# A change to a kernel

A Trainium2 kernel in Tile for eight cores. Each change is traced through the code before it is run; then its result is given, and at the end why.

## The inputs

From the reference program:

~~~python
D_MODEL = 1024
BATCH = 1
SEQ = 512
DEPTH = 2
N_MIXERS = 2
SB_HEADS = 16
SB_HEAD_DIM = D_MODEL // SB_HEADS
Q_BLOCK = 128
HG_EXPAND = 128
HG_HEADS = D_MODEL // HG_EXPAND
HG_KEY_DIM = HG_EXPAND
HG_VAL_DIM = D_MODEL // HG_HEADS
HG_CHUNK = 64
D_FF = 4 * D_MODEL
N_SB = (DEPTH + N_MIXERS - 1) // N_MIXERS
N_HG = DEPTH // N_MIXERS
EPS = 1e-6
CHUNK = 64
CONV_K = 4
GLA_HEADS = 4
GLA_DK = 64
GLA_DV = 128
GLA_QK = GLA_HEADS * GLA_DK
GLA_WIDTH = GLA_HEADS * GLA_DV
GLA_GATE_RANK = 16
GLA_GATE_TEMP = 16.0
DIFF_HEADS = 4
DIFF_DH = 64
DIFF_DV = 2 * DIFF_DH
DIFF_QK = DIFF_HEADS * 2 * DIFF_DH
DIFF_WIDTH = DIFF_HEADS * DIFF_DV
MIX_WIDTH = GLA_WIDTH + DIFF_WIDTH
GLA_CONV_WIDTH = 2 * GLA_QK + GLA_WIDTH
SPLIT_SIZES = (GLA_QK, GLA_QK, GLA_WIDTH, GLA_GATE_RANK, GLA_WIDTH,
               DIFF_QK, DIFF_QK, DIFF_WIDTH, DIFF_WIDTH)
IN_WIDTH = 2 * GLA_QK + 2 * GLA_WIDTH + GLA_GATE_RANK + 2 * DIFF_QK + 2 * DIFF_WIDTH
_drawn_inputs = setup_float32
def setup_float32(seed=0):
    out = dict(first_inputs(seed))
    for name, value in second_inputs(seed + 1).items():
        if name != "x":
            out[name + "_2"] = value
    return out
def setup_float32(seed=0):
    import zlib
    import numpy as np
    out = dict(_drawn_inputs(seed))
    spreads = {}
    factors = {'norm_gains': 2.988,
     'sb_q_gain': 8.0,
     'sb_k_gain': 8.0,
     'hg_norm_gain': 8.0,
     'b_ada_2': 3.701,
     'norm_g_2': 8.0,
     'w_gk_2': 3.286,
     'b_gk_2': 8.0,
     'gla_norm_g_2': 8.0,
     'qn_g_2': 8.0,
     'kn_g_2': 8.0,
     'lam_q1_2': 8.0,
     'lam_k1_2': 8.0,
     'lam_q2_2': 6.952,
     'lam_k2_2': 8.0,
     'diff_norm_g_2': 8.0}
    for name, (base, spread) in spreads.items():
        noise = np.random.default_rng([zlib.crc32(name.encode()), seed]).standard_normal(out[name].shape)
        drawn = base * np.exp(spread * noise) if base else spread * noise
        out[name] = __import__('jax').numpy.asarray(drawn.astype(out[name].dtype))
    for name, factor in factors.items():
        out[name] = (out[name] * factor).astype(out[name].dtype)
    return out
def setup_inputs():
    return {k: jnp.asarray(v).astype(jnp.bfloat16) for k, v in setup_float32(0).items()}
~~~

## The kernel

This version passes the check below. Parts that the changes do not touch are left out, as marked.

~~~python
import math
import numpy as np
import concourse.bass as bass
from concourse import mybir
AF = mybir.ActivationFunctionType
OP = mybir.AluOpType
F32 = mybir.dt.float32
BF = mybir.dt.bfloat16
HF = mybir.dt.float16
GROUPS = [list(range(8))]
EIGHT = ("core_a", "core_b", "hbm")
EPS = 1e-6
# ... lines 13 to 33 left out
class _View:
    def __init__(self, t, shape):
        n = int(np.prod(shape[1:]))
        ap = t[0 : shape[0], 0:n]
        if len(shape) == 3:
            ap = ap.rearrange("p (a b) -> p a b", b=shape[2])
        elif len(shape) == 4:
            ap = ap.rearrange("p (a b c) -> p a b c", b=shape[2], c=shape[3])
        self.ap = ap
    def __getitem__(self, k):
        return self.ap[k]
class _InOrder:
    def __init__(self, tc, eng):
        self.tc, self.eng, self.on = tc, eng, False
# ... lines 48 to 53 left out
def kernel(tc, ins, outs):
    nc = tc.nc
    V, A, G = nc.vector, nc.scalar, nc.gpsimd
    T = _InOrder(tc, nc.tensor)
    from contextlib import ExitStack
    with ExitStack() as es:
        const = es.enter_context(tc.tile_pool(name="const", bufs=1))
        wts = es.enter_context(tc.tile_pool(name="wts", bufs=1))
        act = es.enter_context(tc.tile_pool(name="act", bufs=1))
        wk = es.enter_context(tc.tile_pool(name="wk", bufs=2))
        xch = es.enter_context(tc.tile_pool(name="xch", bufs=1))
        psum = es.enter_context(tc.tile_pool(name="psum", bufs=4, space=bass.MemoryType.PSUM))
        psum2 = es.enter_context(tc.tile_pool(name="psum2", bufs=2, space=bass.MemoryType.PSUM))
# ... lines 67 to 70 left out
        def dma(out, in_):
            nc.sync.dma_start(out=out, in_=in_)
# ... lines 73 to 77 left out
        C = {n: cst[:, i, :] for i, n in enumerate(names)}
# ... lines 79 to 98 left out
        V.tensor_copy(identb[:], C["ident"])
        ident32 = const.tile([128, 128], F32, name="ident32")
        V.tensor_copy(ident32[:], C["ident"])
        prmG = const.tile([128, 128], F32, name="prmG")
        prmS = const.tile([128, 128], F32, name="prmS")
        eps = const.tile([128, 1], F32, name="eps")
# ... lines 105 to 110 left out
        for hf in range(2):
# ... lines 112 to 116 left out
        def load_w1(layer, src=None):
# ... lines 118 to 122 left out
        def load_w2(layer, src=None):
            t = wts.tile([128, 4, 1024], BF, name=f"w2_{layer}", tag="w2", bufs=2)
# ... lines 125 to 152 left out
        def transpose_rows(dst, rows):
            uid[0] += 1
            pt = psum2.tile([128, 128], BF, name=f"ptr{uid[0]}", tag="tp")
            T.transpose(pt[:], rows[:], identb[:])
            V.tensor_copy(dst[:], pt[:])
        def prm(i, n=128):
            return prmA[0:n, i : i + 1]
        def act_(out, in_, func, **kw):
            A.activation(out=out, in_=in_, func=func, **kw)
        uid = [0]
        def tmp(shape, dt, tag, bufs=2):
            uid[0] += 1
            name = f"{tag}_{uid[0]}"
            size = int(np.prod(shape[1:]))
            if tag not in OWN and 128 <= size <= 512:
                tag, bufs, shape1 = ("gf", 9, [128, 512]) if dt == F32 else ("gb", 12, [128, 512])
                t = wk.tile(shape1, dt, name=name, tag=tag, bufs=bufs)
                return _View(t, shape)
            return wk.tile(shape, dt, name=name, tag=tag, bufs=bufs)
        def mm_ps(shape=(128, 512)):
            uid[0] += 1
            return psum.tile(list(shape), F32, name=f"mm{uid[0]}", tag="mm")
        def acc_ps(shape=(128, 512)):
            uid[0] += 1
            return pacc.tile(list(shape), F32, name=f"acc{uid[0]}", tag="acc")
# ... lines 178 to 182 left out
        def gather(out, in_):
            exchange(out, in_, repeat="R p f -> S p R f")
        def a2a(out, in_):
            exchange(out, in_, rearrange="R p S f -> S p R f")
        def norm_transpose(x, scale, shift=None, lo=False):
            uid[0] += 1
            pt = psum2.tile([128, 4, 2, 64], F32, name=f"tp{uid[0]}", tag="tp")
            for j in range(4):
                T.transpose(pt[:, j].rearrange("p h t -> p (h t)"), x[:, j * 128 : j * 128 + 128], ident32[:])
            junk = tmp([128, 512], BF, "junk")
            ss = tmp([128, 1], F32, "ss")
            act_(junk[:], x[:], AF.Square, accum_out=ss[:])
            dss = tmp([128, 64], F32, "dss")
            V.tensor_scalar(out=dss[:], in0=pair32[:, 0:64], scalar1=ss[:], scalar2=None, op0=OP.mult)
            pp = mm_ps((128, 64))
            T.matmul(pp[:], lhsT=ones32[:], rhs=dss[:], start=True, stop=True)
            rb = tmp([128, 64], F32, "rb")
            act_(rb[:], pp[:], AF.Ln, scale=1.0 / 1024, bias=eps[:])
# ... lines 201 to 209 stand in the diff
                return ht
            V.tensor_tensor(out=hm[:], in0=hm[:], in1=rbc, op=OP.mult)
            sbc = shift.unsqueeze(2).to_broadcast([128, 8, 64])
            V.tensor_tensor(out=ht[:, 0], in0=hm[:], in1=sbc, op=OP.add)
            V.tensor_tensor(out=hm[:], in0=hm[:], in1=ht[:, 0], op=OP.subtract)
            V.tensor_tensor(out=ht[:, 1], in0=hm[:], in1=sbc, op=OP.add)
            return ht
        def gather_h(ht, part=0):
            uid[0] += 1
            h = xch.tile([128, 8, 8, 64], HF, name=f"hall{uid[0]}", tag=f"hall{part}", bufs=1)
            exchange(h[:], ht[:, part], repeat="R p k t -> S p k R t")
            return h
        def proj_T(h, w, m=128, low=None):
            ps = mm_ps()
            hs = [h] if low is None else [h, low]
            for hh in hs:
                for k in range(8):
                    T.matmul(ps[0:m, :], lhsT=w(k), rhs=hh[:, k, :, :], start=hh is h and k == 0, stop=hh is hs[-1] and k == 7)
            return ps
        def proj_tok(h, w, n):
            ps = mm_ps((128, 4, n))
            for i in range(4):
                for k in range(8):
                    T.matmul(ps[:, i, :], lhsT=h[:, k, 2 * i : 2 * i + 2, :].rearrange("p r t -> p (r t)"), rhs=w(k), start=k == 0, stop=k == 7)
            return ps
        def sigmoid(src, n, cols, tag, both=False):
            e = tmp([n, cols], F32, tag + "e")
            V.tensor_scalar(out=e[:], in0=src, scalar1=-44.0, scalar2=None, op0=OP.max)
            act_(e[:], e[:], AF.Exp, scale=-1.0)
            t = tmp([n, cols], F32, tag + "t") if both else e
            act_(t[:], e[:], AF.Ln, bias=one[0:n, :])
            act_(t[:], t[:], AF.Exp, scale=-1.0)
            return t, e
        def silu(src, n, cols, out, tag):
            t = sigmoid(src, n, cols, tag)[0]
            V.tensor_tensor(out=out, in0=t[:], in1=src, op=OP.mult)
        def warm(src, n):
            ps = mm_ps()
            for _ in range(n):
                T.matmul(ps[:], lhsT=C["ident"], rhs=src, start=True, stop=True)
        def headnorm(ps, gain, width, out, n=128, lhs=None, low=None):
            sq = tmp([n, 512], BF if low is None else HF, "sq")
            pre = 1.0 if low is None else 0.125
            act_(sq[:], ps, AF.Square, scale=pre)
            sp = mm_ps()
            T.matmul(sp[0:n, :], lhsT=lhs, rhs=sq[:], start=True, stop=True)
            r = tmp([n, 512], F32, "hn")
            act_(r[:], sp[0:n, :], AF.Ln, scale=1.0 / (width * pre * pre), bias=eps[0:n, :])
            act_(r[:], r[:], AF.Exp, scale=-0.5)
            if low is None:
                V.scalar_tensor_tensor(out=out, in0=ps, scalar=gain, in1=r[:], op0=OP.mult, op1=OP.mult)
                return
            V.scalar_tensor_tensor(out=r[:], in0=ps, scalar=gain, in1=r[:], op0=OP.mult, op1=OP.mult)
            A.copy(out, r[:])
            V.tensor_tensor(out=low, in0=r[:], in1=out, op=OP.subtract)
# ... lines 265 to 279 left out
        def new_x(x, y):
            uid[0] += 1
            xn = act.tile([128, 512], F32, name=f"x{uid[0]}", tag="x", bufs=2)
            V.tensor_tensor(out=xn[:], in0=x[:], in1=y[:], op=OP.add)
            return xn
        def out_proj(oT, wo):
            uid[0] += 1
            r = xch.tile([128, 8, 64], HF, name=f"or{uid[0]}", tag="orecv", bufs=2)
            a2a(r[:], oT[:].rearrange("p (s t) -> p s t", s=8))
            warm(oT[:], 3)
            return down([(r[:, k, :], lambda hf, k=k: wo[:, k, hf * 512 : hf * 512 + 512]) for k in range(8)])
        def mlp(x, layer, w1, w2, after=None):
            ht = norm_transpose(x, prmG[:, (layer * 2 + 1) * 8 : (layer * 2 + 1) * 8 + 8])
            h = gather_h(ht)
            warm(ht[:, 0], 9)
            if after:
                after(h[:, 0, 0, :])
            ats = []
            for c in range(4):
                ps = proj_T(h, lambda k, c=c: w1[:, k, c * 128 : c * 128 + 128])
                rl = tmp([128, 512], F32, "rl")
                act_(rl[:], ps[:], AF.Relu)
                at = tmp([128, 512], HF, "at")
# ... lines 303 to 329 stand in the diff
        ssx = const.tile([128, 4], F32, name="ssx")
        for i in range(4):
            uid[0] += 1
            pt = psum2.tile([128, 8, 128], BF, name=f"xtp{i}", tag="tp")
            for k in range(8):
                T.transpose(pt[:, k, :], xf[:, i, k * 128 : k * 128 + 128], identb[:])
            if i % 2:
                A.copy(xT[:, :, i * 128 : i * 128 + 128], pt[:])
            else:
                V.tensor_copy(xT[:, :, i * 128 : i * 128 + 128], pt[:])
        wg = wts.tile([128, 2, 8, 256], BF, name="wg", tag="w2", bufs=2)
        wv = wts.tile([128, 8, 128], HF, name="wv", tag="w1", bufs=2)
        for s in range(2):
            for k in range(8):
                c = slice(s * 128, s * 128 + 128)
                if s == 0:
                    act_(wg[:, 0, k, c], wqkv[:, k, s, :], AF.Copy, scale=prmG[:, k : k + 1])
                else:
                    V.tensor_scalar(out=wg[:, 0, k, c], in0=wqkv[:, k, s, :], scalar1=prmG[:, k : k + 1], scalar2=None, op0=OP.mult)
                V.scalar_tensor_tensor(out=wg[:, 1, k, c], in0=wqkv[:, k, s, :], scalar=prmG[:, k : k + 1], in1=wg[:, 0, k, c], op0=OP.mult, op1=OP.subtract)
# ... lines 350 to 359 left out
        V.tensor_scalar(out=esx[:], in0=ssx[:], scalar1=64 * EPS / 1024, scalar2=64 * EPS * EPS, op0=OP.mult, op1=OP.add)
# ... lines 361 to 364 left out
        V.tensor_copy(blk32[:], C["blk64"])
# ... lines 366 to 378 left out
        T.on = True
        for s in range(2):
            ps = mm_ps()
# ... lines 382 to 385 left out
        T.on = False
        for s, gn in ((0, qg[:]), (1, prmS[:, 1:2])):
            ps = pqk[s]
            sq = tmp([128, 512], F32, "sqx")
            act_(sq[:], ps[:], AF.Square)
            sp = mm_ps()
# ... lines 392 to 403 left out
        (qT, qL), (kT, kL) = qkT
        psv = mm_ps((128, 4, 128))
# ... lines 406 to 408 left out
        vt = tmp([128, 4, 128], HF, "vt", bufs=2)
        for i in range(4):
            act_(vt[:, i, :], psv[:, i, :], AF.Copy, scale=rsx[:, i : i + 1])
        oT = tmp([128, 512], HF, "oT")
        ops = acc_ps()
        st8 = {}
        for hd in range(2):
            hs = slice(hd * 64, hd * 64 + 64)
            for kt in (3, 2, 1, 0):
# ... lines 418 to 422 left out
                T.matmul(z, lhsT=kL[hs, ks], rhs=qT[hs, kt * 128 :], start=False, stop=False)
                T.matmul(z, lhsT=kT[hs, ks], rhs=qL[hs, kt * 128 :], start=False, stop=True)
                a = tmp([128, n], F32, "sba")
                act_(a[:], z, AF.Abs)
                act_(a[:], a[:], AF.Exp, scale=-1.0)
                act_(a[:], a[:], AF.Ln, bias=one[:])
                sp = tmp([128, n], HF, f"sp{kt}", bufs=2)
                V.scalar_tensor_tensor(out=sp[:], in0=z, scalar=0.0, in1=a[:], op0=OP.max, op1=OP.add)
                ls = tmp([128, n], F32, f"sl{kt}", bufs=2)
                V.scalar_tensor_tensor(out=ls[:], in0=z, scalar=0.0, in1=a[:], op0=OP.min, op1=OP.subtract)
                G.tensor_tensor(out=sp[:, 0:128], in0=sp[:, 0:128], in1=C["causal"], op=OP.mult)
                st8[hd, kt] = sp, ls
            for kt in (3, 2, 1, 0):
                n = 512 - kt * 128
                ls = st8[hd, kt][1]
                uid[0] += 1
                Sp = psum2.tile([128, 512], F32, name=f"Sp{uid[0]}", tag="tp")
                for k2 in range(kt, 4):
                    T.matmul(Sp[:, (k2 - kt) * 128 : n], lhsT=C["later"] if k2 == kt else C["ones"], rhs=st8[hd, k2][0][:], start=k2 == kt, stop=k2 == 3)
                V.tensor_tensor(out=ls[:], in0=ls[:], in1=Sp[:, 0:n], op=OP.subtract)
                w = tmp([128, n], HF, "w")
# ... lines 444 to 451 stand in the diff
        for l in range(2):
            s3 = ins["w_ada_2"][l].rearrange("(k p) (s c) -> p s k c", p=128, s=3)
            for s in range(3):
                dma(wada[:, l, s], s3[:, s, :, bass.ds(pid * 128, 128)])
        whg = wts.tile([128, 8, 4, 128], BF, name="whg", tag="win", bufs=2)
        s4 = ins["hg_w_in"][0].rearrange("(k p) (s c) -> p k s c", p=128, s=4)
        def load_whg(src):
            gate([whg[0:1, 0, :, 0]], src)
# ... lines 460 to 465 stand in the diff
        silu(prmA[:, 48:56], 128, 8, cT[:], "c")
        pm = mm_ps((128, 6))
        for l in range(2):
            for s in range(3):
                for k in range(8):
# ... lines 471 to 479 stand in the diff
        dma(wo_hg[:], ins["hg_w_o"][0].rearrange("(k p) c -> p k c", p=128))
        w1_1 = load_w1(1, h[:, 0, 0, :])
        w2_1 = load_w2(1, h[:, 0, 0, :])
        psf = proj_T(h, lambda k: whg[:, k, 1, :])
        kk = tmp([128, 512], F32, "hgk", bufs=1)
        tt, e = sigmoid(psf[:], 128, 512, "hf", both=True)
        V.tensor_tensor(out=kk[:], in0=e[:], in1=tt[:], op=OP.mult)
        psq = proj_T(h, lambda k: whg[:, k, 0, :])
        qq = tmp([128, 512], F32, "hgq", bufs=1)
        silu(psq[:], 128, 512, qq[:], "hf")
        psv = proj_tok(h, lambda k: whg[:, k, 2, :], 128)
        vt = tmp([128, 4, 128], HF, "vt", bufs=2)
        A.copy(vt[:], psv[:])
        ops = acc_ps()
        qbs = [tmp([128, 512], HF, "qT") for i in range(2)]
        kbs = [tmp([128, 512], HF, "kT") for i in range(2)]
        G.memset(qbs[1][:], 0.0)
        G.memset(kbs[1][:], 0.0)
        psg = acc_ps()
        def gate_mm(k):
            T.matmul(psg[:], lhsT=whg[:, k, 3, :], rhs=h[:, k, :, :], start=k == 0, stop=k == 7)
# ... lines 501 to 504 left out
        def hg_scores(qb, kb, mask):
            sp = mm_ps()
# ... lines 507 to 521 left out
        V.tensor_tensor(out=qq[:], in0=qq[:], in1=tt[:], op=OP.mult)
# ... lines 523 to 526 left out
        for i, L in enumerate((1, 2, 4, 8, 16, 32, 64, 128, 256), 1):
# ... lines 528 to 543 left out
            elif L == 64:
                sp = mm_ps((64, 4, 64))
                m = tmp([64, 4, 64], HF, "hgm")
                for u in range(4):
                    T.matmul(sp[:, u, :], lhsT=kb[:, u * 128 : u * 128 + 64], rhs=qb[:, u * 128 + 64 : u * 128 + 128], start=True, stop=True)
                V.tensor_copy(m[:], sp[:])
                for u in range(4):
                    T.matmul(ops[:, u * 128 + 64 : u * 128 + 128], lhsT=vt[0:64, u, :], rhs=m[:, u, :], start=False, stop=False, skip_group_check=True)
            elif L == 128:
                sp = mm_ps()
                m = tmp([128, 512], HF, "hgm")
                for u in range(2):
                    T.matmul(sp[:, u * 128 : u * 128 + 128], lhsT=kb[:, 2 * u * 128 : 2 * u * 128 + 128], rhs=qb[:, (2 * u + 1) * 128 : (2 * u + 2) * 128], start=True, stop=True)
                V.tensor_copy(m[:, 0:256], sp[:, 0:256])
                for u in range(2):
                    T.matmul(ops[:, (2 * u + 1) * 128 : (2 * u + 2) * 128], lhsT=vt[:, 2 * u, :], rhs=m[:, u * 128 : u * 128 + 128], start=False, stop=False, skip_group_check=True)
            else:
                sp = mm_ps()
                m = tmp([128, 512], HF, "hgm")
                for u in range(2):
                    T.matmul(sp[:, u * 256 : u * 256 + 256], lhsT=kb[:, u * 128 : u * 128 + 128], rhs=qb[:, 256:512], start=True, stop=True)
# ... lines 565 to 572 stand in the diff
        V.tensor_tensor(
            out=modT[:], in0=mall[:].rearrange("p k s -> p s k"),
            in1=prmA[:, 56:104].rearrange("p (s k) -> p s k", k=8), op=OP.add)
        scl = []
        for l in range(2):
# ... lines 578 to 587 stand in the diff
            wi = wts.tile([128, 8, 464], BF, name=f"wi{l}", tag="win", bufs=2)
            gate([wi[0:1, 0, 0:464:16]], src)
            off = 0
            for st, wd in (
                (head2 * 64, 64), (head2 * 64 + 256, 64), (pid * 64 + 512, 64), (None, 16),
                (pid * 64 + 1552, 64), (pid * 64 + 2064, 64), (head2 * 128 + 2576, 128),
            ):
                dma(wi[:, :, off : off + wd], win[:, :, 1024:1040] if st is None else win[:, :, bass.ds(st, wd)])
                off += wd
            wgk = wts.tile([128, 64], BF, name=f"wgk{l}")
            dma(wgk[64:80, :], ins["w_gk_2"][l][:, bass.ds(head2 * 64, 64)])
            return wi, wgk
        def load_wz(l, src):
            win = ins["w_in_2"][l].rearrange("(k p) c -> p k c", p=128)
            wz = wts.tile([128, 8, 1024], BF, name=f"wz{l}", tag="wz", bufs=1)
            gate([wz[0:1, 0, 0:1024:512]], src)
            dma(wz[:, :, 0:512], win[:, :, 1040:1552])
            dma(wz[:, :, 512:1024], win[:, :, 3088:3600])
            return wz
        def load_wo2(l, src):
            wo = wts.tile([128, 8, 1024], BF, name=f"wo2_{l}", tag="wo", bufs=1)
# ... lines 609 to 611 left out
        def load_wod(l, src):
            wod = wts.tile([128, 4, 1024], BF, name=f"wod_{l}", tag="w1", bufs=2)
            gate([wod[0:1, 0, 0:1]], src)
            dma(wod[:], ins["w_out_2"][l][512:1024, :].rearrange("(r p) c -> p r c", p=128))
            return wod
        wis = [load_wi(0, hg_h[:, 0, 0, :]), None]
        wzs, wos = [None, None], [None, None]
        def load_mlp1(src):
            wzs[0] = load_wz(0, src)
            wos[0] = load_wo2(0, src)
        x = mlp(x, 1, w1_1, w2_1, load_mlp1)
        lp = const.tile([64, 4], F32, name="lp")
        lv = prmB[0:64, 16:24].rearrange("p (i l) -> p i l", l=2)
        V.tensor_tensor(out=lp[:].rearrange("p (i l) -> p i l", l=2), in0=lv[:, 0::2, :], in1=lv[:, 1::2, :], op=OP.mult)
        pl = mm_ps((128, 4))
        T.matmul(pl[:], lhsT=ones32[0:64, :], rhs=lp[:], start=True, stop=True)
        le = const.tile([128, 4], F32, name="le")
        act_(le[:], pl[:], AF.Exp)
        mlam = const.tile([128, 2], F32, name="mlam")
        V.tensor_tensor(out=mlam[:], in0=le[:, 2:4], in1=le[:, 0:2], op=OP.subtract)
        rst = const.tile([128, 512], F32, name="rst")
# ... lines 633 to 639 stand in the diff
            nlams.append(nlam)
            dqg = const.tile([128, 1], F32, name=f"dqg{l}")
# ... lines 642 to 647 stand in the diff
                V.tensor_scalar(out=dg[:, j, :], in0=C["ident"], scalar1=prmB[:, l * 4 + j : l * 4 + j + 1], scalar2=None, op0=OP.mult)
                V.tensor_scalar(out=dgv[:, j, :], in0=C["ident"][0:64, 0:64], scalar1=prmB[0:64, 8 + l * 4 + j : 9 + l * 4 + j], scalar2=None, op0=OP.mult)
            dgs.append((dg, dgv))
        gates = []
        for l in range(2):
            gb = tmp([128, 8, 64], HF, "gb")
            V.tensor_copy(gb[:], modT[:, l * 3 + 2, :].unsqueeze(2).to_broadcast([128, 8, 64]))
            pg = mm_ps()
            for k in range(8):
                hf, j = k // 4, k % 4
                T.matmul(pg[hf * 64 : hf * 64 + 64, j * 128 : j * 128 + 128], lhsT=gb[:, k, :], rhs=C["ident"], start=True, stop=True)
            gt = const.tile([128, 512], F32, name=f"gate{l}")
            A.copy(gt[:], pg[:])
            gates.append(gt)
        for l in range(2):
            lam_init, nlam = lam_inits[l], nlams[l]
            wi, wgk = wis[l]
            dg, dgv = dgs[l]
# ... lines 666 to 705 stand in the diff
            cs = tmp([128, 512], F32, "cs")
            V.tensor_tensor_scan(cs[64:128, :], rst[64:128, :], lg[64:128, :], 0.0, OP.mult, OP.add)
            csv = cs[64:128, :].rearrange("p (n t) -> p n t", t=64)
            bend = csv[:, :, 63:64]
            aa = tmp([128, 8], F32, "aa")
            act_(aa[64:128, :], bend.rearrange("p n o -> p (n o)"), AF.Exp, scale=1.0 / 16)
            a0 = tmp([64, 8], F32, "a0")
# ... lines 713 to 724 stand in the diff
            V.tensor_tensor(out=kd[64:128, :], in0=gqk[64:128, :], in1=lg[64:128, :], op=OP.mult)
            gvT = tmp([64, 512], HF, "gvT")
# ... lines 727 to 779 stand in the diff
                T.matmul(sp[:, 0:n], lhsT=dhi[0:64, qs], rhs=kT[:, 0:n], start=True, stop=False)
                T.matmul(sp[:, 0:n], lhsT=dlo[0:64, qs], rhs=kT[:, 0:n], start=False, stop=False)
                T.matmul(sp[:, 0:n], lhsT=dhi[0:64, qs], rhs=kL[:, 0:n], start=False, stop=True)
                V.memset(sp[0:64, n - 64 : n], -1e30)
                mx = tmp([128, 1], F32, "mx", bufs=4)
                V.tensor_reduce(out=mx[:], in_=sp[:, 0:n], axis=mybir.AxisListType.X, op=OP.max, negate=True)
                pe = tmp([128, 512], HF, "pe")
                rsum = tmp([128, 1], F32, "rsum", bufs=4)
# ... lines 788 to 818 stand in the diff
            sqv = sq[:].rearrange("p (h j) t -> p j h t", j=2)
            for j in range(2):
                T.matmul(pn[:], lhsT=C["ones"][0:64, 0:64], rhs=sqv[:, j], start=j == 0, stop=j == 1)
# ... lines 822 to 856 stand in the diff
~~~

## The check

Each version is built for the chip and then run in the instruction-level simulator with its race detector on. The run must end, and the outputs must be finite and agree with the reference within bounds. A version can fail by a data race, a semaphore race, a deadlock, NaN or inf, wrong values, a read of memory that it has not written, or a refusal by the build. The simulator fills memory that was never written with NaN and refuses most reads of bytes that still belong to an earlier tile. Tile gives a tile its slot at its first write; tiles of one tag take their slots in the order in which the code first writes them, while other ready work may be reordered; a deadlock over slots is found when the kernel is built.

## Change 1, to the kernel above

~~~diff
--- before.py
+++ after.py
@@ -201,9 +201,9 @@
             act_(rb[:], rb[:], AF.Exp, scale=-0.5)
             rbc = rb[:].unsqueeze(1).to_broadcast([128, 8, 64])
             hm = tmp([128, 8, 64], F32, "hm")
-            V.tensor_tensor(
+            tc.keep_in_program_order(V.tensor_tensor(
                 out=hm[:].rearrange("p (h j) t -> p j h t", h=2), in0=pt[:],
-                in1=scale.rearrange("p (h j) -> p j h", h=2).unsqueeze(3).to_broadcast([128, 4, 2, 64]), op=OP.mult)
+                in1=scale.rearrange("p (h j) -> p j h", h=2).unsqueeze(3).to_broadcast([128, 4, 2, 64]), op=OP.mult))
             ht = tmp([128, 2 if lo else 1, 8, 64], HF, "ht2" if lo else "ht1")
             if not lo:
                 V.tensor_tensor(out=ht[:, 0], in0=hm[:], in1=rbc, op=OP.mult)
@@ -303,27 +303,25 @@
                 V.tensor_tensor(out=at[:], in0=rl[:], in1=ps[:], op=OP.mult)
                 ats.append(at)
             y = acc_ps()
-            rvs = xch.tile([128, 2, 8, 256], HF, name=f"rv{layer}", tag="hall1", bufs=1)
-            for fc in range(2):
-                uid[0] += 1
-                stg = xch.tile([128, 8, 256], HF, name=f"stg{uid[0]}", tag="stg", bufs=2)
-                for s2 in range(4):
-                    ps = mm_ps((128, 2, 256))
-                    for u in range(2):
-                        s = 2 * s2 + u
+            rvs = xch.tile([128, 4096], HF, name=f"rv{layer}", tag="hall1", bufs=1)
+            stgs = xch.tile([128, 4096], HF, name=f"stg{layer}", tag="stg", bufs=1)
+            ev = 0
+            for c0, wd, per in ((0, 384, 1), (384, 128, 4)):
+                stg, rv = (t[:, c0 * 8 : (c0 + wd) * 8].rearrange("p (s c) -> p s c", s=8) for t in (stgs, rvs))
+                for s2 in range(8 // per):
+                    ps = mm_ps((128, per, wd))
+                    for u in range(per):
+                        s = per * s2 + u
                         for c in range(4):
                             for hf in range(2):
-                                c0 = hf * 512 + fc * 256
+                                w0 = hf * 512 + c0
                                 T.matmul(ps[hf * 64 : hf * 64 + 64, u, :], lhsT=ats[c][:, s * 64 : s * 64 + 64],
-                                         rhs=w2[:, c, c0 : c0 + 256], start=c == 0, stop=c == 3)
-                    if s2 % 2:
-                        A.copy(stg[:, 2 * s2 : 2 * s2 + 2, :], ps[:])
-                    else:
-                        V.tensor_copy(stg[:, 2 * s2 : 2 * s2 + 2, :], ps[:])
-                rv = rvs[:, fc]
-                a2a(rv, stg[:])
+                                         rhs=w2[:, c, w0 : w0 + wd], start=c == 0, stop=c == 3)
+                    ev += 1
+                    (A.copy if ev % 2 else V.tensor_copy)(stg[:, per * s2 : per * s2 + per, :], ps[:])
+                a2a(rv, stg)
                 for r in range(8):
-                    T.matmul(y[:, fc * 256 : fc * 256 + 256], lhsT=C["ident"], rhs=rv[:, r, :], start=r == 0, stop=r == 7)
+                    T.matmul(y[:, c0 : c0 + wd], lhsT=C["ident"], rhs=rv[:, r, :], start=r == 0, stop=r == 7)
             return new_x(x, y)
         transpose_rows(prmG, rowsG)
         xT = xch.tile([128, 8, 512], BF, name="xT", tag="hall0", bufs=1)
@@ -444,8 +442,8 @@
                 act_(w[:], ls[:], AF.Exp)
                 G.tensor_tensor(out=w[:, 0:128], in0=w[:, 0:128], in1=C["causal"], op=OP.mult)
                 st8[hd, kt, "w"] = w
-            for kt in range(4):
-                T.matmul(ops[hs, kt * 128 :], lhsT=vt[:, kt, hs], rhs=st8[hd, kt, "w"][:], start=kt == 0, stop=kt == 3)
+            for kt in (3, 2, 1, 0):
+                T.matmul(ops[hs, kt * 128 :], lhsT=vt[:, kt, hs], rhs=st8[hd, kt, "w"][:], start=kt == 3, stop=kt == 0, skip_group_check=True)
         A.copy(oT[:], ops[:])
         x = new_x(x0, out_proj(oT, wo_sb))
         wada = wts.tile([128, 2, 3, 8, 128], BF, name="wada", tag="wz", bufs=1)
@@ -460,6 +458,8 @@
             for s in (1, 0, 2, 3):
                 dma(whg[:, :, s, :], s4[:, :, s, bass.ds(pid * 128, 128)])
         x = mlp(x, 0, w1_0, w2_0, load_whg)
+        ht = norm_transpose(x, prmG[:, 16:24])
+        h = gather_h(ht)
         transpose_rows(prmA, rowsA)
         transpose_rows(prmB, rowsB)
         cT = const.tile([128, 8], HF, name="cT")
@@ -471,9 +471,7 @@
                     T.matmul(pm[:, l * 3 + s : l * 3 + s + 1], lhsT=wada[:, l, s, k, :], rhs=cT[:, k : k + 1], start=k == 0, stop=k == 7)
         mown = const.tile([128, 6], F32, name="mown")
         V.tensor_copy(mown[:], pm[:])
-        ht = norm_transpose(x, prmG[:, 16:24])
-        h = gather_h(ht)
-        warm(ht[:, 0], 9)
+        warm(ht[:, 0], 6)
         hg_h = h
         wo_hg = wts.tile([128, 8, 1024], BF, name="wo_hg", tag="wo", bufs=1)
         gate([wo_hg[0:1, 0, 0:1]], h[:, 0, 0, :])
@@ -565,8 +563,7 @@
                 V.tensor_copy(m[:], sp[:])
                 for u in range(2):
                     T.matmul(ops[:, 256:512], lhsT=vt[:, u, :], rhs=m[:, u * 256 : u * 256 + 256], start=False, stop=u == 1, skip_group_check=True)
-        sg = tmp([128, 512], F32, "sg", bufs=1)
-        V.tensor_copy(sg[:], sigmoid(psg[:], 128, 512, "hf")[0][:])
+        sg = sigmoid(psg[:], 128, 512, "hf")[0]
         mall = const.tile([128, 8, 6], F32, name="mall")
         gather(mall[:], mown[:])
         modT = const.tile([128, 6, 8], F32, name="modT")
@@ -578,10 +575,17 @@
             sc = const.tile([128, 8], F32, name=f"scl{l}")
             V.scalar_tensor_tensor(out=sc[:], in0=modT[:, l * 3 + 1, :], scalar=1.0, in1=prmA[:, 32 + l * 8 : 40 + l * 8], op0=OP.add, op1=OP.mult)
             scl.append(sc)
-        on = tmp([128, 512], F32, "on")
-        headnorm(ops[:], prm(104), 128, on[:], lhs=C["ones"])
+        sq = tmp([128, 512], BF, "sq")
+        act_(sq[:], ops[:], AF.Square)
+        sp = mm_ps()
+        T.matmul(sp[:], lhsT=C["ones"], rhs=sq[:], start=True, stop=True)
+        og = tmp([128, 512], F32, "og")
+        V.scalar_tensor_tensor(out=og[:], in0=ops[:], scalar=prm(104), in1=sg[:], op0=OP.mult, op1=OP.mult)
+        r = tmp([128, 512], F32, "hn")
+        act_(r[:], sp[:], AF.Ln, scale=1.0 / 128, bias=eps[:])
+        act_(r[:], r[:], AF.Exp, scale=-0.5)
         oT = tmp([128, 512], HF, "oT")
-        V.tensor_tensor(out=oT[:], in0=on[:], in1=sg[:], op=OP.mult)
+        V.tensor_tensor(out=oT[:], in0=og[:], in1=r[:], op=OP.mult)
         x = new_x(x, out_proj(oT, wo_hg))
         def load_wi(l, src):
             win = ins["w_in_2"][l].rearrange("(k p) c -> p k c", p=128)
@@ -633,7 +637,7 @@
         V.memset(rst[64:128, :], 1.0)
         V.memset(rst[64:128, 0:512:64], 0.0)
         lam_inits = [0.8 - 0.6 * math.exp(-0.3 * l) for l in range(2)]
-        nlams, dqgs, dgs = [], [], []
+        nlams, dqgs, dgs, gdls = [], [], [], []
         for l in range(2):
             nlam = const.tile([128, 1], F32, name=f"nlam{l}")
             V.tensor_scalar(out=nlam[:], in0=mlam[:, l : l + 1], scalar1=-lam_inits[l], scalar2=None, op0=OP.add)
@@ -642,6 +646,9 @@
             V.tensor_copy(dqg[:], prm(111 + l))
             V.tensor_scalar(out=dqg[0:64, :], in0=prm(111 + l, 64), scalar1=0.125, scalar2=None, op0=OP.mult)
             dqgs.append(dqg)
+            gdl = const.tile([128, 1], F32, name=f"gdl{l}")
+            V.tensor_scalar(out=gdl[:], in0=prm(109 + l), scalar1=1.0 - lam_inits[l], scalar2=None, op0=OP.mult)
+            gdls.append(gdl)
             dg = const.tile([128, 4, 128], HF, name=f"dg{l}")
             dgv = const.tile([64, 4, 64], HF, name=f"dgv{l}")
             for j in range(4):
@@ -666,40 +673,57 @@
             ht = norm_transpose(x, scl[l][:], shift=modT[:, l * 3, :], lo=True)
             h = gather_h(ht)
             hl = gather_h(ht, 1)
+            T.on = True
             wz = wzs[l]
             zg = _View(tmp([128, 512], F32, "hgT", bufs=1), [64, 8, 64])
             zd = tmp([128, 4, 64], F32, "zd", bufs=1)
-            pz = mm_ps()
+            uid[0] += 1
+            pz = psum2.tile([128, 512], F32, name=f"pz{uid[0]}", tag="tp")
             for m in range(8):
                 for k in range(8):
                     T.matmul(pz[0:64, m * 64 : m * 64 + 64], lhsT=wz[:, k, m * 64 : m * 64 + 64], rhs=ht[:, 0, k, :], start=k == 0, stop=k == 7)
-            silu(pz[0:64, :], 64, 512, zg[:].rearrange("p m t -> p (m t)"), "zz")
-            zgv = zg[:].rearrange("p (h j) t -> p j h t", j=2)
-            for j in range(2):
-                V.tensor_scalar(out=zgv[:, j], in0=zgv[:, j], scalar1=prm((107, 117)[j] + l, 64), scalar2=None, op0=OP.mult)
-            pz = mm_ps((128, 256))
+            pz2 = psum2.tile([128, 256], F32, name=f"pzd{uid[0]}", tag="tp")
             for m in range(4):
                 for k in range(8):
-                    T.matmul(pz[:, m * 64 : m * 64 + 64], lhsT=wz[:, k, 512 + m * 128 : 640 + m * 128], rhs=ht[:, 0, k, :], start=k == 0, stop=k == 7)
-            silu(pz[:], 128, 256, zd[:].rearrange("p m t -> p (m t)"), "zy")
-            V.tensor_scalar(out=zd[:], in0=zd[:], scalar1=prm(109 + l), scalar2=1.0 - lam_init, op0=OP.mult, op1=OP.mult)
+                    T.matmul(pz2[:, m * 64 : m * 64 + 64], lhsT=wz[:, k, 512 + m * 128 : 640 + m * 128], rhs=ht[:, 0, k, :], start=k == 0, stop=k == 7)
+            zgv = zg[:].rearrange("p (h j) t -> p j h t", j=2)
+            sz = sigmoid(pz[0:64, :], 64, 512, "zz")[0]
+            sz2 = sigmoid(pz2[:], 128, 256, "zy")[0]
+            ups = proj_T(h, lambda k: wi[:, k, 128:208], 80)
+            uv = tmp([64, 515], HF, "uv", bufs=1)
+            V.memset(uv[:, 0:3], 0.0)
+            glr = tmp([128, 512], HF, "glr")
+            V.tensor_copy(glr[64:80, :], ups[64:80, :])
+            A.copy(uv[:, 3:515], ups[0:64, :])
             ups = proj_T(h, lambda k: wi[:, k, 0:128])
             uqk = tmp([128, 515], HF, "uqk", bufs=1)
             V.memset(uqk[:, 0:3], 0.0)
             V.tensor_copy(uqk[:, 3:515], ups[:])
-            ups = proj_T(h, lambda k: wi[:, k, 128:208], 80)
-            uv = tmp([64, 515], HF, "uv", bufs=1)
-            V.memset(uv[:, 0:3], 0.0)
-            A.copy(uv[:, 3:515], ups[0:64, :])
-            glr = tmp([128, 512], HF, "glr")
-            V.tensor_copy(glr[64:80, :], ups[64:80, :])
             pk = mm_ps()
             T.matmul(pk[64:128, :], lhsT=wgk[64:80, :], rhs=glr[64:80, :], start=True, stop=True)
+            psd = mm_ps()
+            for k in range(8):
+                T.matmul(psd[:], lhsT=wi[:, k, 208:336], rhs=h[:, k, :, :], start=k == 0, stop=False)
+            for k in range(8):
+                T.matmul(psd[:], lhsT=wi[:, k, 208:336], rhs=hl[:, k, :, :], start=False, stop=k == 7)
+            cq = mm_ps()
+            for j in range(4):
+                T.matmul(cq[:], lhsT=dg[:, j, :], rhs=uqk[:, j : j + 512], start=j == 0, stop=j == 3)
+            cv = mm_ps()
+            for j in range(4):
+                T.matmul(cv[0:64, :], lhsT=dgv[:, j, :], rhs=uv[:, j : j + 512], start=j == 0, stop=j == 3)
+            psv = acc_ps((128, 4, 128))
+            for i in range(4):
+                for k in range(8):
+                    T.matmul(psv[:, i, :], lhsT=h[:, k, 2 * i : 2 * i + 2, :].rearrange("p r t -> p (r t)"), rhs=wi[:, k, 336:464], start=k == 0, stop=k == 7)
             bg = prmA[64:128, 115 + l : 116 + l]
             la = tmp([128, 512], F32, "la")
             act_(la[64:128, :], pk[64:128, :], AF.Abs, bias=bg)
             act_(la[64:128, :], la[64:128, :], AF.Exp, scale=-1.0)
             act_(la[64:128, :], la[64:128, :], AF.Ln, bias=one[64:128, :])
+            dhi = tmp([128, 512], HF, "qT")
+            dlo = tmp([128, 512], HF, "qL", bufs=1)
+            headnorm(psd[:], dqgs[l][:], 64, dhi[:], lhs=C["blk64"], low=dlo[:])
             lg = tmp([128, 512], F32, "lg")
             V.tensor_scalar(out=lg[64:128, :], in0=pk[64:128, :], scalar1=bg, scalar2=0.0, op0=OP.add, op1=OP.min)
             V.tensor_tensor(out=lg[64:128, :], in0=lg[64:128, :], in1=la[64:128, :], op=OP.subtract)
@@ -713,12 +737,19 @@
             dma(a0[:], aa[64:128, :])
             V.tensor_tensor(out=lg[64:128, :].rearrange("p (n t) -> p n t", t=64), in0=bend.to_broadcast([64, 8, 64]), in1=csv, op=OP.subtract)
             act_(lg[64:128, :], lg[64:128, :], AF.Exp, scale=1.0 / 16)
-            cq = mm_ps()
-            for j in range(4):
-                T.matmul(cq[:], lhsT=dg[:, j, :], rhs=uqk[:, j : j + 512], start=j == 0, stop=j == 3)
-            cv = mm_ps()
-            for j in range(4):
-                T.matmul(cv[0:64, :], lhsT=dgv[:, j, :], rhs=uv[:, j : j + 512], start=j == 0, stop=j == 3)
+            szv = sz[:].rearrange("p (h j t) -> p j h t", j=2, t=64)
+            pzv = pz[0:64, :].rearrange("p (h j t) -> p j h t", j=2, t=64)
+            for j in range(2):
+                tc.keep_in_program_order(V.scalar_tensor_tensor(
+                    out=zgv[:, j], in0=szv[:, j], scalar=prm((107, 117)[j] + l, 64), in1=pzv[:, j], op0=OP.mult, op1=OP.mult))
+            tc.keep_in_program_order(V.scalar_tensor_tensor(
+                out=zd[:].rearrange("p m t -> p (m t)"), in0=sz2[:], scalar=gdls[l][:], in1=pz2[:], op0=OP.mult, op1=OP.mult))
+            kT = _View(tmp([128, 512], HF, "kT"), [64, 512])
+            kL = _View(tmp([128, 512], HF, "kL", bufs=1), [64, 512])
+            for src_, dst, eng in ((dhi, kT, A.copy), (dlo, kL, V.tensor_copy)):
+                sh = mm_ps()
+                T.matmul(sh[0:64, :], lhsT=C["ident"][64:128, 64:128], rhs=src_[64:128, :], start=True, stop=True)
+                eng(dst[:], sh[0:64, :])
             gqk = tmp([128, 512], F32, "hgk", bufs=1)
             silu(cq[:], 128, 512, gqk[:], "hf")
             kd = tmp([128, 512], HF, "kd")
@@ -727,53 +758,16 @@
             silu(cv[0:64, :], 64, 512, gvT[:], "zz")
             gq = tmp([64, 512], HF, "gq")
             V.tensor_scalar(out=gq[:], in0=gqk[0:64, :], scalar1=0.125, scalar2=None, op0=OP.mult)
-            psd = proj_T(h, lambda k: wi[:, k, 208:336], low=hl)
-            dhi = tmp([128, 512], HF, "qT")
-            dlo = tmp([128, 512], HF, "qL", bufs=1)
-            headnorm(psd[:], dqgs[l][:], 64, dhi[:], lhs=C["blk64"], low=dlo[:])
-            kT = _View(tmp([128, 512], HF, "kT"), [64, 512])
-            kL = _View(tmp([128, 512], HF, "kL", bufs=1), [64, 512])
-            for src_, dst, eng in ((dhi, kT, A.copy), (dlo, kL, V.tensor_copy)):
-                sh = mm_ps()
-                T.matmul(sh[0:64, :], lhsT=C["ident"][64:128, 64:128], rhs=src_[64:128, :], start=True, stop=True)
-                eng(dst[:], sh[0:64, :])
-            psv = proj_tok(h, lambda k: wi[:, k, 336:464], 128)
             vt = tmp([128, 4, 128], HF, "vt", bufs=2)
             A.copy(vt[:], psv[:])
             wos_d = load_wod(l, hl[:, 0, 0, :])
             if l == 0:
                 wis[1] = load_wi(1, hl[:, 0, 0, :])
+                wzs[1] = load_wz(1, hl[:, 0, 0, :])
             else:
                 wos[1] = load_wo2(1, hl[:, 0, 0, :])
-            kv = tmp([128, 2, 4, 64], HF, "kv")
-            for w, (srcT, idn) in enumerate(((kd[64:128, :], C["ident"][64:128, 64:128]), (gvT[:, :], C["ident"][0:64, 0:64]))):
-                uid[0] += 1
-                pt = psum2.tile([128, 4, 64], HF, name=f"tp{uid[0]}", tag="tp")
-                for i in range(4):
-                    T.transpose(pt[:, i, :], srcT[:, i * 128 : i * 128 + 128], idn)
-                V.tensor_copy(kv[:, w], pt[:])
-            pus = [mm_ps((64, 4, 64)), mm_ps((64, 4, 64))]
-            for n in range(8):
-                i, u = n // 2, n % 2
-                us = slice(u * 64, u * 64 + 64)
-                T.matmul(pus[u][:, i, :], lhsT=kv[us, 0, i, :], rhs=kv[us, 1, i, :], start=True, stop=True)
-            st = _View(tmp([128, 512], F32, "hgq", bufs=1), [64, 8, 64])
-            V.tensor_copy(st[:, 0, :], pus[0][:, 0, :])
-            for n in range(1, 8):
-                V.scalar_tensor_tensor(out=st[:, n, :], in0=st[:, n - 1, :], scalar=a0[:, n : n + 1], in1=pus[n % 2][:, n // 2, :], op0=OP.mult, op1=OP.add)
-            stb = tmp([64, 8, 64], HF, "stb", bufs=1)
-            A.copy(stb[:], st[:])
-            po = mm_ps()
-            for n in range(8):
-                T.matmul(po[0:64, n * 64 : n * 64 + 64], lhsT=stb[:, n, :], rhs=gq[:, n * 64 : n * 64 + 64], start=True, stop=True)
-            go = tmp([64, 512], HF, "go")
-            A.copy(go[:], po[0:64, :])
-            uid[0] += 1
-            gr = xch.tile([64, 8, 64], HF, name=f"gr{uid[0]}", tag="gr", bufs=2)
-            a2a(gr[:], go[:].rearrange("p (s t) -> p s t", s=8))
-            dps = acc_ps()
             pes = {}
-            for qt in range(4):
+            def diff_scores(qt):
                 n = (qt + 1) * 128
                 qs = slice(qt * 128, qt * 128 + 128)
                 sp = mm_ps()
@@ -788,31 +782,73 @@
                 act_(pe[:, 0:n], sp[:, 0:n], AF.Exp, bias=mx[:], accum_out=rsum[:])
                 rinv = tmp([128, 1], F32, "rinv", bufs=4)
                 V.reciprocal(rinv[:], rsum[:])
-                dgn = tmp([128, 128], HF, "dgn")
+                dgn = tmp([128, 128], HF, "dgn", bufs=4)
                 V.tensor_scalar(out=dgn[:], in0=C["ident"], scalar1=rinv[:], scalar2=None, op0=OP.mult)
                 pes[qt] = pe, dgn
-            for qt in range(4):
+            def diff_transpose(qt):
                 n = (qt + 1) * 128
-                qs = slice(qt * 128, qt * 128 + 128)
                 pe, dgn = pes[qt]
                 tp = mm_ps()
                 for kt in range(qt + 1):
                     T.matmul(tp[:, kt * 128 : kt * 128 + 128], lhsT=pe[:, kt * 128 : kt * 128 + 128], rhs=dgn[:], start=True, stop=True)
                 pT = tmp([128, 512], HF, "pT")
-                if qt % 2:
-                    A.copy(pT[:, 0:n], tp[:, 0:n])
-                else:
-                    V.tensor_copy(pT[:, 0:n], tp[:, 0:n])
+                (A.copy if qt % 2 else V.tensor_copy)(pT[:, 0:n], tp[:, 0:n])
+                pes[qt] = pT
+            dps = acc_ps()
+            def diff_out(qt):
                 for kt in range(qt + 1):
-                    T.matmul(dps[:, qs], lhsT=vt[:, kt, :], rhs=pT[:, kt * 128 : kt * 128 + 128], start=kt == 0, stop=kt == qt)
+                    T.matmul(dps[:, qt * 128 : qt * 128 + 128], lhsT=vt[:, kt, :], rhs=pes[qt][:, kt * 128 : kt * 128 + 128], start=kt == 0, stop=kt == qt)
+            for qt in (3, 2, 1):
+                diff_scores(qt)
+            kv = tmp([128, 2, 4, 64], HF, "kv")
+            for w, (srcT, idn) in enumerate(((kd[64:128, :], C["ident"][64:128, 64:128]), (gvT[:, :], C["ident"][0:64, 0:64]))):
+                uid[0] += 1
+                pt = psum2.tile([128, 4, 64], HF, name=f"tp{uid[0]}", tag="tp")
+                for i in range(4):
+                    T.transpose(pt[:, i, :], srcT[:, i * 128 : i * 128 + 128], idn)
+                V.tensor_copy(kv[:, w], pt[:])
+            diff_scores(0)
+            pus = []
+            for u in range(2):
+                uid[0] += 1
+                pus.append(psum2.tile([64, 4, 64], F32, name=f"pu{uid[0]}", tag="tp"))
+            for n in range(8):
+                i, u = n // 2, n % 2
+                us = slice(u * 64, u * 64 + 64)
+                T.matmul(pus[u][:, i, :], lhsT=kv[us, 0, i, :], rhs=kv[us, 1, i, :], start=True, stop=True)
+            st = _View(tmp([128, 512], F32, "hgq", bufs=1), [64, 8, 64])
+            V.tensor_copy(st[:, 0, :], pus[0][:, 0, :])
+            for n in range(1, 8):
+                V.scalar_tensor_tensor(out=st[:, n, :], in0=st[:, n - 1, :], scalar=a0[:, n : n + 1], in1=pus[n % 2][:, n // 2, :], op0=OP.mult, op1=OP.add)
+            stb = tmp([64, 8, 64], HF, "stb", bufs=1)
+            A.copy(stb[:], st[:])
+            diff_transpose(3)
+            diff_transpose(2)
+            diff_out(3)
+            diff_transpose(1)
+            diff_out(2)
+            diff_transpose(0)
+            po = mm_ps()
+            for n in range(8):
+                T.matmul(po[0:64, n * 64 : n * 64 + 64], lhsT=stb[:, n, :], rhs=gq[:, n * 64 : n * 64 + 64], start=True, stop=True)
+            go = tmp([64, 512], HF, "go")
+            A.copy(go[:], po[0:64, :])
+            uid[0] += 1
+            gr = xch.tile([64, 8, 64], HF, name=f"gr{uid[0]}", tag="gr", bufs=2)
+            a2a(gr[:], go[:].rearrange("p (s t) -> p s t", s=8))
+            diff_out(1)
+            diff_out(0)
             do = tmp([128, 512], HF, "do")
-            A.copy(do[:], dps[:])
+            V.tensor_copy(do[:], dps[:])
             uid[0] += 1
             dr = xch.tile([128, 8, 64], HF, name=f"dr{uid[0]}", tag="dr", bufs=2)
             a2a(dr[:], do[:].rearrange("p (s t) -> p s t", s=8))
-            if l == 0:
-                wzs[1] = load_wz(1, hl[:, 0, 0, :])
             wo, wod = wos[l], wos_d
+            T.on = False
+            T.on = True
+            warm(do[:], 3)
+            gz = tmp([64, 8, 64], F32, "gz")
+            V.tensor_tensor(out=gz[:], in0=gr[:], in1=zg[:], op=OP.mult)
             sq = tmp([64, 8, 64], BF, "gsq")
             act_(sq[:], gr[:], AF.Square)
             pn = mm_ps((64, 4, 64))
@@ -822,35 +858,41 @@
             rg = tmp([64, 4, 64], F32, "rg")
             act_(rg[:], pn[:], AF.Ln, scale=1.0 / 128, bias=eps[0:64, :])
             act_(rg[:], rg[:], AF.Exp, scale=-0.5)
-            V.tensor_tensor(out=zgv, in0=zgv, in1=rg[:].unsqueeze(1).to_broadcast([64, 2, 4, 64]), op=OP.mult)
-            yg = tmp([64, 8, 64], HF, "yg")
-            V.tensor_tensor(out=yg[:], in0=gr[:], in1=zg[:], op=OP.mult)
+            warm(do[:], 2)
             drv = dr[:].rearrange("p (h m) t -> p m h t", m=2)
             od = tmp([128, 4, 64], F32, "od")
+            odf = od[:].rearrange("p h t -> p (h t)")
             V.scalar_tensor_tensor(out=od[:], in0=drv[:, 1], scalar=nlam[:], in1=drv[:, 0], op0=OP.mult, op1=OP.add)
             sq = tmp([128, 256], BF, "dsq")
-            act_(sq[:], od[:].rearrange("p h t -> p (h t)"), AF.Square)
+            act_(sq[:], odf, AF.Square)
             pn = mm_ps((128, 256))
             T.matmul(pn[:], lhsT=C["ones"], rhs=sq[:], start=True, stop=True)
+            yg = tmp([64, 8, 64], HF, "yg")
+            V.tensor_tensor(out=yg[:].rearrange("p (h j) t -> p j h t", j=2), in0=gz[:].rearrange("p (h j) t -> p j h t", j=2),
+                            in1=rg[:].unsqueeze(1).to_broadcast([64, 2, 4, 64]), op=OP.mult)
             rd = tmp([128, 256], F32, "rd")
             act_(rd[:], pn[:], AF.Ln, scale=1.0 / 128, bias=eps[:])
             act_(rd[:], rd[:], AF.Exp, scale=-0.5)
-            odf = od[:].rearrange("p h t -> p (h t)")
             V.tensor_tensor(out=odf, in0=odf, in1=zd[:].rearrange("p h t -> p (h t)"), op=OP.mult)
             yd = tmp([128, 4, 64], HF, "yd")
             V.tensor_tensor(out=yd[:].rearrange("p h t -> p (h t)"), in0=odf, in1=rd[:], op=OP.mult)
             prs = [(yg[:, r, :], lambda hf, r=r: wo[0:64, r, hf * 512 : hf * 512 + 512]) for r in range(8)]
             prs += [(yd[:, r, :], lambda hf, r=r: wod[:, r, hf * 512 : hf * 512 + 512]) for r in range(4)]
             y = down(prs)
+            T.on = False
             yt = tmp([128, 512], F32, "yt")
-            V.tensor_tensor(out=yt[:], in0=y[:], in1=gates[l][:], op=OP.mult)
             if l == 0:
+                V.tensor_tensor(out=yt[:], in0=y[:], in1=gates[l][:], op=OP.mult)
                 x = new_x(x, yt)
             else:
                 xb = tmp([128, 512], BF, "xb")
-                V.tensor_tensor(out=xb[:], in0=x[:], in1=yt[:], op=OP.add)
-        fin = xch.tile([128, 8, 512], BF, name="fin", tag="hall0", bufs=1)
-        gather(fin[:], xb[:])
-        ov = outs[0][0].rearrange("(r t) (h c) -> h t r c", t=64, h=2)
-        for hf in range(2):
-            dma(ov[hf], fin[hf * 64 : hf * 64 + 64, :, :])
+                fin = xch.tile([128, 2, 8, 256], BF, name="fin", tag="hall0", bufs=1)
+                ov = outs[0][0].rearrange("(r t) (h u c) -> h u t r c", t=64, h=2, u=2)
+                for u in range(2):
+                    c = slice(u * 256, u * 256 + 256)
+                    V.tensor_tensor(out=yt[:, c], in0=y[:, c], in1=gates[l][:, c], op=OP.mult)
+                    V.tensor_tensor(out=xb[:, c], in0=x[:, c], in1=yt[:, c], op=OP.add)
+                    gather(fin[:, u], xb[:, c])
+                for u in range(2):
+                    for hf in range(2):
+                        dma(ov[hf, u], fin[hf * 64 : hf * 64 + 64, u])
~~~

### Trace

1. Hunks in order.
 - `norm_transpose`: the `hm` product is wrapped in `tc.keep_in_program_order`.
 - `mlp`: `rvs`/`stgs` become flat [128,4096] fp16; column pieces are 384 and 128 wide; tag `stg` goes to bufs 1.
 - First mixer: the `ops` accumulation runs kt 3,2,1,0.
 - `ht`/`h` for the second mixer move ahead of `transpose_rows(prmA...)`; `warm` is 6.
 - `sg` stays in the sigmoid's tile; `headnorm` is unrolled with `og` and `r`.
 - New `gdls` constants.
 - Layer loop: `T.on = True`; `pz`, `pz2` move to tag `tp`; `ups`, `pk`, `psd`, `cq`, `cv`, `psv` are issued up front; `headnorm` moves between `la` and `lg`.
 - Gates, `kT`/`kL` and silus move; the score, transpose and output steps become functions; `pus` uses `tp`; `load_wz(1)` is earlier.
 - Tail: `gz`, `yg` reordered; `fin` is gathered in two halves.

2. `mlp` sizes. Piece one: c0=0, wd=384, per=1, eight tiles (128,1,384), 1536 B, one bank. Piece two: c0=384, wd=128, per=4, two tiles of 2048 B. Staging elements are 0:3072 and 3072:4096, which fills 4096 exactly. Weight columns `w0 = hf*512 + c0` end at 384 or 512 within each half, so all 1024 are covered. The old staging was 2×4096 B and the new is 1×8192 B. `rvs` is 8192 B, as before.

3. Accumulation flags in `mlp`. For each u, all four c finish before the next u starts, so the next `start` clears only finished columns. The two hf groups lie in partitions 0–63 and 64–127, different quadrants, which the Trainium skill's PSUM page gives as independent. `y[:, 0:384]` finishes on the first exchange; `y[:, 384:512]` needs the second. Values hold.

4. Does reversing kt lose sums in `ops`? kt=3 with start writes columns 384:512 and clears the bank's bits on the two quadrants of `hs`. kt=2 writes 256:512: columns 256:383 have clear bits and are overwritten, 384:511 accumulate. kt=0 last writes 0:512: 0:127 overwrite, the rest add. Every pair overlaps at 384:512, so Tile orders them. hd=1 uses the other quadrants. Correct, by the per-element rule.

5. Second mixer's output. `og` = ops·gain·sg, then times `r` = rsqrt of the mean square: algebraically the old product. `in0=ops[:]` is the one PSUM input and `sg` is in SBUF. `prmG` is transposed early, so the moved `norm_transpose(x, prmG[:, 16:24])` reads written bytes. `gdl` reads `prm(109 + l)` after `transpose_rows(prmA, rowsA)`.

6. `tp` ring (2 slots) in the layer: pt of the norm, then `pz`, `pz2`, then kv's two `pt`, then two `pu`. `pz` and `pz2` are released by the `scalar_tensor_tensor` calls that write `zgv` and `zd`, each with one PSUM input. By data alone those need `sz`, `sz2` and constants. No `tp` tile is needed in between, so this ring advances.

7. `mm` ring: `psum` has bufs=4 and `mm_ps` uses the single tag `mm`. First writes in code order in the layer, after `pp`:
 - `ups` (128:208), slot 1
 - `ups` (0:128), slot 2
 - `pk`, slot 3
 - `psd`, slot 4
 - `cq`, needs one free
 - `cv`, needs one free
 - `sp` inside `headnorm`, needs one free.
 The first `ups` is released by the `glr` and `uv` copies, so `cq` takes it. The second is released by the `uqk` copy, so `cv` takes it. `psv` is in `acc`. The four slots now hold `pk`, `psd`, `cq`, `cv`, and `sp` must wait for one of them.

8. Which of these can be released before `sp` is written?
 - `psd`: its last readers are in `headnorm`, `V.scalar_tensor_tensor(out=r[:], in0=ps, ...)`, after `r` is formed from `sp`. Not before.
 - `pk`: read by the Abs into `la`, and by `V.tensor_scalar(out=lg[64:128, :], in0=pk[64:128, :], ...)`. The second is the first write of `lg`.
 - `cq`: read by `silu(cq[:], ...)`, whose sigmoid first-writes an F32 tile `hfe`.
 - `cv`: read by `silu(cv[0:64, :], ...)`, first-writing `zze`.
 By data alone `lg` does not depend on `headnorm`, so an out-of-order `lg` could release `pk`.

9. May `lg` be written early? In `tmp`, an F32 tile of 128 to 512 elements whose tag is not in `OWN` goes to `"gf", 9`. `la`, `hn`, `lg`, `hfe` and `zze` are all [*,512] F32. Code order of first writes in `gf` is `la`, then `r` (tag `hn`), then `lg`, `cs`, and later the silu tiles. Tiles of one tag are first written in code order. The first write of `r` is `act_(r[:], sp[0:n, :], AF.Ln, ...)`, which reads `sp`.
 The cycle: `sp` waits for an `mm` slot; `pk` releases only after `lg` is written; `lg` waits its turn behind `r`; `r` waits for `sp`. `cq` and `cv` close the same way, because their sigmoid tiles stand after `lg`. `psd` closes through `r` itself.
 Before the change, `lg` was written from `pk` before `psd` and `headnorm` existed, so no such ring arose.

10. What could open it: `OWN` is in lines left out. If `hn` or `lg` had its own tag, `lg` could overtake `r` and `pk` would free. Neither call passes an explicit `bufs`, unlike `hgk`, `hgT` or `qL`, so nothing printed suggests their own tags. This remains open.

11. The `gb` ring (12), under the strict PE order. Before kv, the live tiles could be dhi, dlo, kT, kL, kd, gvT, gq, vt, and pe/dgn for 3 and 2: twelve. The kv transposes, after `sp1` in PE order, need no `pe1`; they free kd and gvT for `pe1`, `dgn1`. `kv` then wants a thirteenth, but the score matmuls of qt=0 follow the transposes on PE and free dhi, dlo, kT, kL. It advances.

12. Remaining places. `load_wz(1)` reuses the only `wz` slot after the `pz` and `pz2` matmuls, which come earlier. `fin` is 2·8·256·2 = 8192 B, the size of `hall0`; both halves are written by `gather` before `ov[hf, u]` is stored. `yg` and `yd` are the old products regrouped, with `1 - lam_init` now in `gdl`. `psd` sums h then hl with one start and one stop.

13. Weighing. Arithmetic, accumulation flags and sizes close. The one fault is the slot cycle among `pk`, `psd`, `cq`, `cv` in `mm` against `hn` before `lg` in `gf`; it does not depend on timing and would be met when the kernel is built. It hinges on `OWN` lacking both tags. The forecast is a deadlock over slots.

Verdict before the run: it deadlocks (chance of passing: 30 in 100).

### Result

The version deadlocked.

~~~text
concourse.bass_interp.DeadlockException: Deadlock detected!
Tile mm248_1876 (needed by I-1877, InstMatmult from kernel.py::51) is waiting for a slot of tag 'mm' of pool 'psum' (bufs=4); all of that tag's slots are held by mm239_1806, mm240_1808, mm241_1825, mm242_1830.
If the tiles on a line above must be live at the same time, raise bufs= for their tag or give some of them another tag.
Core 0, ins I-1879, InstActivation from kernel.py::161 deadlocked waiting for instruction I-1877, InstMatmult from kernel.py::51 to complete in instruction I-1879
Core 0, ins I-1880, InstActivation from kernel.py::161 deadlocked waiting for instruction I-1879, InstActivation from kernel.py::161 to complete in instruction I-1880
Core 0, ins I-1881, InstTensorScalarPtr from kernel.py::262 deadlocked waiting for instruction I-1880, InstActivation from kernel.py::161 to complete in instruction I-1881
Core 0, ins I-1882, InstTensorCopy from kernel.py::263 deadlocked waiting for instruction I-1881, InstTensorScalarPtr from kernel.py::262 to complete in instruction I-1882
Core 0, ins I-1883, InstTensorTensor from kernel.py::264 deadlocked waiting for instruction I-1881, InstTensorScalarPtr from kernel.py::262 to complete in instruction I-1883
Core 0, ins I-1883, InstTensorTensor from kernel.py::264 deadlocked waiting for instruction I-1882, InstTensorCopy from kernel.py::263 to complete in instruction I-1883
Core 0, ins I-1885, InstTensorScalarPtr from kernel.py::728 deadlocked waiting for instruction I-1879, InstActivation from kernel.py::161 to start in instruction I-1885
Core 0, ins I-1886, InstTensorTensor from kernel.py::729 deadlocked waiting for instruction I-1885, InstTensorScalarPtr from kernel.py::728 to complete in instruction I-1886
Core 0, ins I-1886, InstTensorTensor from kernel.py::729 deadlocked waiting for instruction I-1879, InstActivation from kernel.py::161 to start in instruction I-1886
Core 0, ins I-1888, InstTensorScalarPtr from concourse/ke
~~~

## Trying a fix

Step 9 found it: `mm239` to `mm242` are `pk`, `psd`, `cq`, `cv`; `mm248` is `headnorm`'s `sp`. I-1885, the first `lg` write, waits for I-1879, `r`'s first write, to start. Writing `lg` before `headnorm` frees `pk`, without another PSUM bank.

~~~diff
--- before.py
+++ after.py
@@ -722,10 +722,10 @@
             act_(la[64:128, :], la[64:128, :], AF.Exp, scale=-1.0)
             act_(la[64:128, :], la[64:128, :], AF.Ln, bias=one[64:128, :])
+            lg = tmp([128, 512], F32, "lg")
+            V.tensor_scalar(out=lg[64:128, :], in0=pk[64:128, :], scalar1=bg, scalar2=0.0, op0=OP.add, op1=OP.min)
+            V.tensor_tensor(out=lg[64:128, :], in0=lg[64:128, :], in1=la[64:128, :], op=OP.subtract)
             dhi = tmp([128, 512], HF, "qT")
             dlo = tmp([128, 512], HF, "qL", bufs=1)
             headnorm(psd[:], dqgs[l][:], 64, dhi[:], lhs=C["blk64"], low=dlo[:])
-            lg = tmp([128, 512], F32, "lg")
-            V.tensor_scalar(out=lg[64:128, :], in0=pk[64:128, :], scalar1=bg, scalar2=0.0, op0=OP.add, op1=OP.min)
-            V.tensor_tensor(out=lg[64:128, :], in0=lg[64:128, :], in1=la[64:128, :], op=OP.subtract)
             cs = tmp([128, 512], F32, "cs")
             V.tensor_tensor_scan(cs[64:128, :], rst[64:128, :], lg[64:128, :], 0.0, OP.mult, OP.add)
~~~

The order in `gf` becomes `la`, `lg`, `r`, `cs`. Both readers of `pk` then finish without `sp`, which takes that slot; `psd` follows, and two slots serve `sh`. Values and tile counts stay the same. About eight `gf` tiles are live at most, under nine. The main risk is a fault hidden behind this one, such as the full `gb` ring of twelve before `pe` of block 1, or the split final gather; both appear to close. Chance of passing: 83 in 100.

The patched version passed the check.

The run confirms that no slot cycle is left and that the check's values agree; nothing was run on a chip. The patch cures the fault. Moving the `tensor_scalar` alone would free `pk`; the subtraction moved with it is not needed for that. It gives up `headnorm` standing ahead of `lg` in the code, while the hoisted matmuls stay. The forecast's eight live `gf` tiles rest on the left-out `OWN`, so that count is likely, not shown. No other printed place needs mending.

## Why change 1 failed

The rule is the stated one on slots: tiles of one tag are first written in code order, so a reader that would free a PSUM slot can be held by the place of its own output tile in another tag. Before the change, `lg` was written from `pk` before `psd` was allocated, so neither the slot of `pk` nor the turn of `lg` depended on `headnorm`.

On a chip. The build stops while the instructions are being ordered, so no program exists and nothing reaches a chip.

The trace in hindsight. The forecast was right, and steps 7 to 9 decided it.

Step 10's open doubt about `OWN`, in left-out lines, is settled: I-1885 waits for I-1879 "to start", which fits `hn` and `lg` sharing a tag and leaves no room for `lg` to overtake `r`.

Step 11's count of twelve also rests on the left-out `OWN`: it places `dlo`, `kL` and `dgn` in `gb`, though their calls pass an explicit `bufs`, which step 10 takes as a hint of a tag of their own. The pass of the patched version shows that this ring does not deadlock, not that twelve tiles are live in it.

Step 6's `tp` ring is likewise unchanged in the patched version, and it did not deadlock.

To carry over. When matmuls are hoisted so that several PSUM tiles of one tag are live together, list the readers that free each slot, and check that at least one slot is freed by readers whose own output tiles do not queue, in a shared tag, behind a tile that needs the next PSUM slot. Not every slot has to pass: in the patched version the readers of `cq` and `cv` still stand behind `r` in the code, and the slot of `pk` is enough.
